# A change to a kernel

A Trainium2 kernel in Tile for eight cores. Each change is traced through the code before it is run; then its result is given, and at the end why.

## The inputs

From the reference program:

~~~python
D_MODEL = 1024
BATCH = 1
SEQ = 256
DEPTH = 2
N_MIXERS = 2
N_SSD_LAYERS = (DEPTH + 1) // 2
N_SC_LAYERS = DEPTH // 2
RMS_EPS = 1e-5
D_FF = 2816
SSD_EXPAND = 2
SSD_D_INNER = SSD_EXPAND * D_MODEL
SSD_HEAD_DIM = 64
SSD_N_HEADS = SSD_D_INNER // SSD_HEAD_DIM
SSD_N_GROUPS = 4
SSD_HEADS_PER_GROUP = SSD_N_HEADS // SSD_N_GROUPS
SSD_D_STATE = 128
SSD_CONV_W = 4
SSD_CHUNK = 128
SSD_CONV_DIM = SSD_D_INNER + 2 * SSD_N_GROUPS * SSD_D_STATE
SSD_IN_DIM = SSD_D_INNER + SSD_CONV_DIM + SSD_N_HEADS
SSD_DT_MIN = 1e-3
SSD_DT_MAX = 1e-1
SC_CONV_W = 3
kernel_name = "hybrid_ssd_shortconv_macaron"
_drawn_inputs = setup_float32
def setup_float32(seed: int = 0) -> dict:
    key = jax.random.key(0)
    ks = jax.random.split(key, 20)
    f32 = jnp.float32
    nrm = lambda k, shape, fan_in: jax.random.normal(k, shape, f32) * (fan_in ** -0.5)
    x = jax.random.normal(ks[0], (BATCH, SEQ, D_MODEL), f32)
    norm_w = 1.0 + 0.01 * jax.random.normal(ks[1], (DEPTH, 3, D_MODEL), f32)
    ffn_w_gate = nrm(ks[2], (DEPTH, 2, D_MODEL, D_FF), D_MODEL)
    ffn_w_up = nrm(ks[3], (DEPTH, 2, D_MODEL, D_FF), D_MODEL)
    ffn_w_down = nrm(ks[4], (DEPTH, 2, D_FF, D_MODEL), D_FF)
    ssd_w_in = nrm(ks[5], (N_SSD_LAYERS, D_MODEL, SSD_IN_DIM), D_MODEL)
    ssd_conv_w = nrm(ks[6], (N_SSD_LAYERS, SSD_CONV_W, SSD_CONV_DIM), SSD_CONV_W)
    ssd_conv_b = 0.01 * jax.random.normal(ks[7], (N_SSD_LAYERS, SSD_CONV_DIM), f32)
    dt0 = jnp.exp(jax.random.uniform(ks[8], (N_SSD_LAYERS, SSD_N_HEADS), f32)
                  * (math.log(SSD_DT_MAX) - math.log(SSD_DT_MIN)) + math.log(SSD_DT_MIN))
    ssd_dt_bias = dt0 + jnp.log(-jnp.expm1(-dt0))
    ssd_a_log = jnp.log(jax.random.uniform(ks[9], (N_SSD_LAYERS, SSD_N_HEADS), f32, 1.0, 16.0))
    ssd_d = 1.0 + 0.1 * jax.random.normal(ks[10], (N_SSD_LAYERS, SSD_N_HEADS), f32)
    ssd_norm_w = 1.0 + 0.01 * jax.random.normal(ks[11], (N_SSD_LAYERS, SSD_D_INNER), f32)
    ssd_w_out = nrm(ks[12], (N_SSD_LAYERS, SSD_D_INNER, D_MODEL), SSD_D_INNER)
    sc_w_in = nrm(ks[13], (N_SC_LAYERS, D_MODEL, 3 * D_MODEL), D_MODEL)
    sc_conv_w = nrm(ks[14], (N_SC_LAYERS, SC_CONV_W, D_MODEL), SC_CONV_W)
    sc_w_out = nrm(ks[15], (N_SC_LAYERS, D_MODEL, D_MODEL), D_MODEL)
    final_norm_w = 1.0 + 0.01 * jax.random.normal(ks[16], (D_MODEL,), f32)
    return {"x": x, "norm_w": norm_w, "ffn_w_gate": ffn_w_gate, "ffn_w_up": ffn_w_up,
            "ffn_w_down": ffn_w_down, "ssd_w_in": ssd_w_in, "ssd_conv_w": ssd_conv_w,
            "ssd_conv_b": ssd_conv_b, "ssd_dt_bias": ssd_dt_bias, "ssd_a_log": ssd_a_log,
            "ssd_d": ssd_d, "ssd_norm_w": ssd_norm_w, "ssd_w_out": ssd_w_out,
            "sc_w_in": sc_w_in, "sc_conv_w": sc_conv_w, "sc_w_out": sc_w_out,
            "final_norm_w": final_norm_w}
def setup_float32(seed=0):
    import zlib
    import numpy as np
    out = dict(_drawn_inputs(seed))
    spreads = {}
    factors = {'norm_w': 2.96,
     'ssd_conv_b': 4.222,
     'ssd_norm_w': 21.238,
     'final_norm_w': 32.724,
     'ssd_d': 8.0}
    for name, (base, spread) in spreads.items():
        noise = np.random.default_rng([zlib.crc32(name.encode()), seed]).standard_normal(out[name].shape)
        drawn = base * np.exp(spread * noise) if base else spread * noise
        out[name] = __import__('jax').numpy.asarray(drawn.astype(out[name].dtype))
    for name, factor in factors.items():
        out[name] = (out[name] * factor).astype(out[name].dtype)
    return out
def setup_inputs():
    return {k: jnp.asarray(v).astype(jnp.bfloat16) for k, v in setup_float32(0).items()}
~~~

## The kernel

This version passes the check below. Parts that the changes do not touch are left out, as marked.

~~~python
from concourse import mybir
import concourse.bass as bass
BF = mybir.dt.bfloat16
F32 = mybir.dt.float32
ALU = mybir.AluOpType
ACTF = mybir.ActivationFunctionType
ET = mybir.EngineType
D = 1024
FL = 352
EPS = 1e-5
SHARD = ("core_a", "core_b", "hbm")
def input_shard_spec():
    return {
        "ffn_w_gate": (None, None, None, SHARD),
        "ffn_w_up": (None, None, None, SHARD),
        "ffn_w_down": (None, None, SHARD, None),
        "ssd_w_out": (None, SHARD, None),
        "ssd_norm_w": (None, SHARD),
        "ssd_dt_bias": (None, SHARD),
        "ssd_a_log": (None, SHARD),
        "ssd_d": (None, SHARD),
        "sc_conv_w": (None, None, SHARD),
        "sc_w_out": (None, SHARD, None),
    }
def kernel(tc, ins, outs):
    nc = tc.nc
    with (
        tc.sbuf_pool(name="wts", bufs=1) as wp,
        tc.sbuf_pool(name="cst", bufs=1) as cp,
        tc.sbuf_pool(name="xch", bufs=1) as xp,
        tc.sbuf_pool(name="wrk", bufs=1) as sp,
        tc.psum_pool(name="ps", bufs=1) as pp,
    ):
        K = Kern(tc, nc, ins, outs, wp, cp, xp, sp, pp)
        K.build()
class Kern:
    def __init__(self, tc, nc, ins, outs, wp, cp, xp, sp, pp):
        self.tc, self.nc, self.ins, self.outs = tc, nc, ins, outs
        self.wp, self.cp, self.xp, self.sp, self.pp = wp, cp, xp, sp, pp
    def after(self, inst, anchors):
        for a in anchors:
            self.tc.add_manual_dep(inst.ins, a.ins.name,
                                   mybir.DependencyInfo(mybir.DependencyClass.Sync, mybir.DependencyReason.SCHED_ONLY),
                                   reason="keep the DMA queues free for the exchanges")
    def alloc(self):
        wp, cp = self.wp, self.cp
        self.wf = {}
        for i in range(4):
            self.wf[i] = (wp.tile([128, 8 * FL + 32], BF, name=f"wg{i}"), wp.tile([128, 8 * FL + 32], BF, name=f"wu{i}"),
                          wp.tile([128, 3, D], BF, name=f"wd{i}"))
        self.w_dt = wp.tile([128, 8, 4], BF, name="w_dt")
        self.w_xi = wp.tile([128, 8, 512], BF, name="w_xi")
        self.w_z = wp.tile([128, 8, 256], BF, name="w_z")
        self.w_so = wp.tile([128, 2, D], BF, name="w_so")
        self.w_sc = wp.tile([128, 8, 384], BF, name="w_sc")
        self.w_sco = wp.tile([128, D], BF, name="w_sco")
        self.stage = cp.tile([48, 128], BF, name="stage")
        self.stage2 = cp.tile([21, 128], BF, name="stage2")
        self.brow = cp.tile([128, 512], BF, name="brow")
        self.h4 = cp.tile([128, 3, 4], BF, name="h4")
        self.fw = cp.tile([128, D], BF, name="fw")
        self.xs = {(h, j): cp.tile([128, D], BF, name=f"xs{h}{j}") for h in range(2) for j in range(2)}
        self.xs_n = {0: 0, 1: 0}
    def ffn_pieces(self, i):
        ins, S = self.ins, self.nc.sync
# ... lines 66 to 78 left out
    def loads_early(self):
        nc, ins, xp = self.nc, self.ins, self.xp
        V = nc.vector
        x = ins["x"]
        self.xin = {h: xp.tile([128, D], BF, name=f"x0_{h}") for h in range(2)}
# ... lines 84 to 139 left out
    def loads_rows(self):
        gpl = (self.pid_pl // 2) * 128
        cw, st, P = self.ins["ssd_conv_w"][0], self.stage2, self.nc.gpsimd
        P.dma_start(out=st[0:8, :], in_=cw[:, bass.ds(self.pid_pl * 256, 256)].rearrange("k (c p) -> k c p", p=128))
        P.dma_start(out=st[8:12, :], in_=cw[:, bass.ds(gpl + 2048, 128)])
        P.dma_start(out=st[12:16, :], in_=cw[:, bass.ds(gpl + 2560, 128)])
        P.dma_start(out=st[16:19, :], in_=self.ins["sc_conv_w"][0])
        P.dma_start(out=st[19:21, :], in_=self.ins["ssd_norm_w"].rearrange("a (m p) -> (a m) p", p=128))
    def release(self, key, anchor):
        for p in self.queue.pop(key, []):
            self.after(p(), anchor)
    def consts_early(self):
        nc, cp = self.nc, self.cp
        V, P = nc.vector, nc.gpsimd
        identf = cp.tile([128, 128], F32, name="identf")
        P.memset(identf[:], 0.0)
        P.affine_select(out=identf[:], in_=identf[:], compare_op=ALU.not_equal, fill=1.0,
                        base=0, pattern=[[-1, 128]], channel_multiplier=1)
        self.ones_b = cp.tile([128, 128], BF, name="ones_b")
        V.memset(self.ones_b[:], 1.0)
        self.ones32 = cp.tile([128, 128], F32, name="ones32")
        V.memset(self.ones32[:], 1.0)
        self.mhalf = cp.tile([128, 1], F32, name="mhalf")
        V.memset(self.mhalf[:], -0.5)
        self.ident = cp.tile([128, 128], BF, name="ident")
        self.ident32 = cp.tile([128, 128], F32, name="ident32")
        self.identf = identf
    def consts_ident(self):
        V = self.nc.vector
        V.tensor_copy(self.ident[:], self.identf[:])
        V.tensor_scalar(self.ident32[:], self.identf[:], 32.0, None, ALU.mult)
    def consts_mid(self):
        nc, cp = self.nc, self.cp
        V, P = nc.vector, nc.gpsimd
        self.sel1 = cp.tile([128, 128], BF, name="sel1")
        self.selh = cp.tile([128, 128], BF, name="selh")
        self.selr = cp.tile([128, 128], BF, name="selr")
        for t in (self.sel1, self.selh, self.selr):
            V.memset(t[:], 0.0)
        with nc.allow_low_precision("one-hot sum"):
            V.tensor_reduce(out=self.sel1[:, 0:16], in_=self.ident.rearrange("p (r t) -> p t r", t=16),
                            axis=mybir.AxisListType.X, op=ALU.add)
        V.tensor_scalar(self.selh[:, 0:16], self.sel1[:, 0:16], 0.5, None, ALU.mult)
        V.tensor_copy(self.selr[:, 0:16], self.ident[:, 0:16])
        self.triu = cp.tile([128, 128], F32, name="triu")
        P.memset(self.triu[:], 1.0)
        P.affine_select(out=self.triu[:], in_=self.triu[:], compare_op=ALU.is_ge, fill=0.0,
                        base=0, pattern=[[1, 128]], channel_multiplier=-1)
        self.mneg = cp.tile([128, 128], BF, name="mneg")
        P.memset(self.mneg[:], 0.0)
        P.affine_select(out=self.mneg[:], in_=self.mneg[:], compare_op=ALU.is_ge, fill=-1e30,
                        base=0, pattern=[[1, 128]], channel_multiplier=-1)
        self.xpad = cp.tile([128, 2, 2, 2, 128], BF, name="xpad")
        self.xapad = cp.tile([128, 2, 2, 128], BF, name="xapad")
        P.memset(self.xpad[:], 0.0)
        P.memset(self.xapad[:], 0.0)
    def consts_norm(self):
        nc, cp = self.nc, self.cp
        ps = self.pp.tile([128, 48], BF, name="msc", tag="R1")
        nc.tensor.transpose(ps[:], self.stage[:], self.ident[0:48, 0:48])
        self.cols = cp.tile([128, 48], F32, name="cols")
        nc.vector.tensor_copy(self.cols[:], ps[:])
        self.nw = self.cols.rearrange("p (i k) -> p i k", k=8)
    def consts_cols(self):
        nc, cp = self.nc, self.cp
        V = nc.vector
        ps = self.pp.tile([128, 22], BF, name="msc2", tag="xt0")
        nc.tensor.transpose(ps[:, 0:21], self.stage2[:], self.ident[0:21, 0:21])
        self.cols2 = cp.tile([128, 24], F32, name="cols2")
        V.tensor_copy(self.cols2[:, 0:21], ps[:, 0:21])
        self.cdx = cp.tile([128, 4, 2, 128], BF, name="cdx")
        self.cdb = cp.tile([128, 4, 2, 128], BF, name="cdb")
        self.cds = cp.tile([128, 3, 128], BF, name="cds")
    def diag_x(self, ks):
        for k in ks:
            for c in range(2):
                self.nc.scalar.activation(self.cdx[:, k, c, :], self.ident[:], ACTF.Copy, scale=self.cols2[:, k * 2 + c:k * 2 + c + 1])
    def diag_b(self):
        for k in range(4):
            for c in range(2):
                self.nc.gpsimd.tensor_scalar(self.cdb[:, k, c, :], self.ident[:], self.cols2[:, 8 + 4 * c + k:9 + 4 * c + k], None, ALU.mult)
    def consts_pool(self):
        P, cp = self.nc.gpsimd, self.cp
        idv = self.identf.rearrange("p (a b t) -> p a b t", b=2, t=16)
        self.pairm = cp.tile([128, 128], BF, name="pairmb")
# ... lines 225 to 227 left out
        self.triub = cp.tile([128, 128], BF, name="triub")
        P.tensor_copy(self.triub[:], self.triu[:])
        self.ntriub = cp.tile([128, 128], BF, name="ntriub")
        P.tensor_scalar(self.ntriub[:], self.triu[:], -1.0, None, ALU.mult)
        self.up = cp.tile([128, 4, 3 + 256], BF, name="up")
        P.memset(self.up[:, :, 0:3], 0.0)
        self.cup = cp.tile([128, 2 + 256], BF, name="cup")
        P.memset(self.cup[:, 0:2], 0.0)
    def consts_ssd(self):
        nc, cp = self.nc, self.cp
        V, A = nc.vector, nc.scalar
        self.h4f = cp.tile([128, 3, 4], F32, name="h4f")
        V.tensor_copy(self.h4f[:], self.h4[:])
        self.dh = cp.tile([128, 4], F32, name="dh")
        V.tensor_scalar(self.dh[:], self.h4f[:, 2, :], 0.5, None, ALU.mult)
        self.na = cp.tile([128, 4], F32, name="na")
        A.activation(self.na[:], self.h4f[:, 1, :], ACTF.Exp)
    def consts_late(self):
        for k in range(3):
            self.nc.vector.tensor_scalar(self.cds[:, k, :], self.ident[:], self.cols2[:, 16 + k:17 + k], None, ALU.mult)
    def scale_wso(self):
        for m in range(2):
            w = self.w_so[:, m, :]
            self.nc.gpsimd.tensor_scalar(w, w, self.cols2[:, 19 + m:20 + m], None, ALU.mult)
    def warm(self, n, tag):
        T = self.nc.tensor
        ps = self.pp.tile([128, 128], F32, name="warm", tag=tag)
        for _ in range(n):
            T.matmul(ps[:], self.ones_b[:], self.ones_b[:], start=True, stop=True)
    def T(self, h, i):
        self.T_sq(h, i)
        self.T_pe(h, i)
        self.T_ev(h, i)
    def T_sq(self, h, i):
        if i > 0:
            self.cc.wait_inc(*self.pend_x.pop(h), acquire=[self.xin[h][:]])
        self.sq_act(h)
        self.sq_inv(h)
    def sq_act(self, h):
        nc, sp = self.nc, self.sp
        self.s1 = sp.tile([128, 1], F32, name="ss1", tag=f"ss1{h}")
        j1 = sp.tile([128, D], BF, name="j1", tag="j1")
        nc.scalar.activation(j1[:], self.xin[h][:], ACTF.Square, accum_out=self.s1[:])
    def sq_inv(self, h):
        nc, sp = self.nc, self.sp
        iv = sp.tile([128, 1], F32, name="inv", tag=f"inv{h}")
        st = sp.tile([128, 1], F32, name="sst", tag=f"sst{h}")
        nc.gpsimd.tensor_scalar(st[:], self.s1[:], float(D * EPS), None, ALU.add)
        nc.gpsimd.tensor_tensor(out=iv[:], in0=st[:], in1=self.mhalf[:], op=ALU.pow)
        self.inv[h] = iv
    def T_pe(self, h, i):
        nc, sp, pp = self.nc, self.sp, self.pp
        xin = self.xin[h]
        pz = pp.tile([128, 2, 128], BF, name="xTz_ps", tag="R0")
        p0 = pp.tile([128, 4, 128], BF, name="xT0_ps", tag="xt0")
        p1 = pp.tile([128, 2, 128], BF, name="xT1_ps", tag="xt1")
        for k in range(8):
            out = pz[:, k, :] if k < 2 else p0[:, k - 2, :] if k < 6 else p1[:, k - 6, :]
            nc.tensor.transpose(out, xin[:, k * 128:(k + 1) * 128], self.ident[:])
        self.tp[h] = (pz, p0, p1)
    def T_ev(self, h, i):
        nc, sp, pp = self.nc, self.sp, self.pp
        xin = self.xin[h]
        pz, p0, p1 = self.tp[h]
        xT = sp.tile([128, 8, 128], BF, name="xT", tag=f"xT{h}")
        for k in (0, 2, 4):
            src = pz[:] if k == 0 else p0[:, k - 2:k, :]
            nc.vector.tensor_tensor(out=xT[:, k:k + 2, :], in0=src,
                                    in1=self.nw[:, i, k:k + 2].unsqueeze(2).to_broadcast([128, 2, 128]), op=ALU.mult)
        for k in (6, 7):
            nc.scalar.activation(xT[:, k, :], p1[:, k - 6, :], ACTF.Copy, scale=self.nw[:, i, k:k + 1])
        self.xT[h] = xT
    def IB(self, h):
        self.IB_dg(h)
        self.IB_mm(h)
    def IB_dg(self, h):
        self.dg = self.sp.tile([128, 128], F32, name="dg", tag="dg")
        self.nc.vector.tensor_scalar(self.dg[:], self.ident32[:], self.inv[h][:], None, ALU.mult)
    def IB_mm(self, h):
        nc, sp, pp = self.nc, self.sp, self.pp
        ib = pp.tile([128, 128], F32, name="ib", tag="xt1")
        nc.tensor.matmul(ib[:], self.ones32[:], self.dg[:], start=True, stop=True)
        ibs = sp.tile([128, 128], F32, name="ibs", tag=f"ibs{h}")
        nc.scalar.copy(ibs[:], ib[:])
        self.ib[h] = ibs
    KO = tuple(range(8))
    def proj(self, out, w, c0, xT):
        for j, k in enumerate(self.KO):
            self.nc.tensor.matmul(out, w[:, k, c0:c0 + 128], xT[:, k, :], start=j == 0, stop=j == 7)
    def fproj(self, out, w, c0, xT):
        for j, k in enumerate(self.KO):
            self.nc.tensor.matmul(out, w[:, k * FL + c0:k * FL + c0 + 128], xT[:, k, :], start=j == 0, stop=j == 7)
    def gate(self, h, f):
        gp = self.pp.tile([128, 3, 128], F32, name="gp", tag="X")
        g = self.wf[f][0]
        self.IB_dg(h)
        for k in range(8):
            if k == 6:
                self.IB_mm(h)
            for m in range(3):
                self.nc.tensor.matmul(gp[:, m, :], g[:, k * FL + m * 128:k * FL + m * 128 + 128], self.xT[h][:, k, :],
                                      start=k == 0 and m == 0, stop=k == 7, skip_group_check=True)
        self.gp = gp
    def silu(self, h):
        nc, sp = self.nc, self.sp
        gs = sp.tile([128, 3, 128], F32, name="gs", tag="gs")
        nc.vector.tensor_tensor(out=gs[:], in0=self.gp[:], in1=self.ib[h].unsqueeze(1).to_broadcast([128, 3, 128]), op=ALU.mult)
        sg = sp.tile([128, 3, 128], F32, name="sg", tag="sg")
        nc.scalar.activation(sg[:], gs[:], ACTF.Silu)
        self.sg[h] = sg
    def upp(self, h, f):
        nc, sp, pp = self.nc, self.sp, self.pp
        u = self.wf[f][1]
        u01 = pp.tile([128, 2, 128], F32, name="u01", tag="Y")
        u2 = pp.tile([128, 128], F32, name="u2", tag="D1")
        for m in range(2):
            self.fproj(u01[:, m, :], u, m * 128, self.xT[h])
        self.fproj(u2[:], u, 256, self.xT[h])
        si = sp.tile([128, 3, 128], F32, name="si", tag="si")
        aT = sp.tile([128, 3, 128], BF, name="aT", tag=f"aT{h}")
        V = nc.vector
        V.tensor_tensor(out=si[:, 0:2, :], in0=self.sg[h][:, 0:2, :], in1=self.ib[h].unsqueeze(1).to_broadcast([128, 2, 128]), op=ALU.mult)
        V.tensor_tensor(out=si[:, 2, :], in0=self.sg[h][:, 2, :], in1=self.ib[h][:], op=ALU.mult)
        V.tensor_tensor(out=aT[:, 0:2, :], in0=u01[:], in1=si[:, 0:2, :], op=ALU.mult)
        V.tensor_tensor(out=aT[:, 2, :], in0=u2[:], in1=si[:, 2, :], op=ALU.mult)
        self.aT[h] = aT
    def down(self, h, f, step):
        aT, wd = self.aT[h], self.wf[f][2]
        self.out_mm([(aT[:, 0, :], wd[:, 0, :]), (aT[:, 1, :], wd[:, 1, :]), (aT[0:96, 2, :], wd[0:96, 2, :])])
    def outproj(self, h, step, pairs, extra=None):
        self.out_mm(pairs)
        self.out_ev(h, step, extra)
    def out_mm(self, pairs):
        nc, pp = self.nc, self.pp
        n = len(pairs)
        self.dp = [pp.tile([128, 512], F32, name=f"dp{j}", tag=f"D{j}") for j in range(2)]
        for j in range(2):
            for q, (a, wt) in enumerate(pairs):
                nc.tensor.matmul(self.dp[j][:], a, wt[:, j * 512:(j + 1) * 512], start=q == 0, stop=q == n - 1)
    def out_ev(self, h, step, extra=None):
        nc, sp = self.nc, self.sp
        w = D + (2 if extra is not None else 0)
        pay = sp.tile([128, D + 2], BF, name="pay", tag=f"pay{h}")[:, 0:w]
        last = [nc.vector.tensor_copy(pay[:, 0:512], self.dp[0][:]),
                nc.scalar.copy(pay[:, 512:1024], self.dp[1][:])]
        if extra is not None:
            ex = extra()
            nc.vector.tensor_copy(pay[:, D:D + 1], ex)
            nc.vector.tensor_tensor(out=pay[:, D + 1:D + 2], in0=ex, in1=pay[:, D:D + 1], op=ALU.subtract)
        rv = self.rbuf[step, h]
        s = self.sems.pop()
        inc = self.cc.remote_dma_broadcast_einops(rv[:], pay, remote_sem=s, rearrange="R (S t) f -> S (R t) f")
        self.pend_r[h] = (s, inc)
        self.release(("send", step, h), last)
    def gnorm(self, h):
        nc, sp, pp = self.nc, self.sp, self.pp
        rv = self.rbuf[1, h]
        self.cc.wait_inc(*self.pend_r.pop(h), acquire=[rv[:]])
        pr = pp.tile([128, 1], F32, name="pr", tag="xt1")
        for e in range(2):
            nc.tensor.matmul(pr[:], self.pairm[:], rv[:, D + e:D + e + 1], start=e == 0, stop=e == 1)
        st = sp.tile([128, 1], F32, name="gst", tag=f"gst{h}")
        nc.vector.tensor_scalar(st[:], pr[:], float(512 * EPS), 1.0 / 512, ALU.add, ALU.mult)
        iv = sp.tile([128, 1], F32, name="giv", tag=f"giv{h}")
        nc.gpsimd.tensor_tensor(out=iv[:], in0=st[:], in1=self.mhalf[:], op=ALU.pow)
        self.giv[h] = iv
    def gsel(self, h):
        self.sels[h] = self.sp.tile([128, 128], BF, name="sels", tag=f"sels{h}")
        self.nc.vector.tensor_scalar(self.sels[h][:], self.sel1[:], self.giv[h][:], None, ALU.mult)
    def red(self, h, step):
        self.red_mm(h, step)
        self.red_ev(h, step)
    def red_pre(self, h, full=False):
        nc, pp = self.nc, self.pp
        xo = self.xs[h, self.xs_n[h]]
        rp1 = pp.tile([128, 512], F32, name="rp1", tag="R1")
        nc.tensor.matmul(rp1[:], self.selr[:], xo[:, 512:1024], start=True, stop=False)
        self.pre[h] = rp1
    def red_mm(self, h, step, act=False):
        nc, pp = self.nc, self.pp
        rv = self.rbuf[step, h]
        sel = self.sel1 if step == 4 else self.selh
        if h not in self.pre:
            self.red_pre(h)
        rp0 = pp.tile([128, 512], F32, name="rp0", tag="R0")
        rp1 = self.pre.pop(h)
        if act:
            nc.tensor.matmul(rp0[:], self.selr[:], self.xs[h, self.xs_n[h]][:, 0:512], start=True, stop=False)
        if step == 1:
            sel = self.sels[h]
        else:
            self.cc.wait_inc(*self.pend_r.pop(h), acquire=[rv[:]])
        nc.tensor.matmul(rp0[:], sel[:], rv[:, 0:512], start=not act, stop=True)
        nc.tensor.matmul(rp1[:], sel[:], rv[:, 512:1024], start=False, stop=True)
        self.rp = (rp0, rp1)
    def red_ev(self, h, step, act=False):
        nc, rp = self.nc, self.rp
        j = self.xs_n[h]
        xo, xn = self.xs[h, j], self.xs[h, 1 - j]
        self.xs_n[h] = 1 - j
        if act:
            a = nc.scalar.copy(xn[0:16, 0:512], rp[0][0:16, :])
        else:
            a = nc.vector.tensor_tensor(out=xn[0:16, 0:512], in0=rp[0][0:16, :], in1=xo[0:16, 0:512], op=ALU.add)
        last = [a, nc.scalar.copy(xn[0:16, 512:1024], rp[1][0:16, :])]
        xb = self.gbuf[step, h]
        s = self.sems.pop()
        inc = self.cc.remote_dma_broadcast_einops(xb[:], xn[0:16, :], remote_sem=s, repeat="R t f -> S (R t) f")
        self.pend_x[h] = (s, inc)
        self.xin[h] = xb
        self.release(("gath", step, h), last)
    def s_dt(self, h):
        nc, sp, pp = self.nc, self.sp, self.pp
        T, xT = nc.tensor, self.xT[h]
        dp = pp.tile([128, 4], F32, name="dtp", tag="D1")
        xb = pp.tile([128, 2, 128], F32, name="xb", tag="R0" if h else "X")
        for k in range(8):
            for m in range(2):
                T.matmul(xb[:, m, :], self.w_xi[:, k, 256 + m * 128:384 + m * 128], xT[:, k, :],
                         start=k == 0 and m == 0, stop=k == 7, skip_group_check=True)
            T.matmul(dp[:], xT[:, k, :], self.w_dt[:, k, :], start=k == 0, stop=k == 7)
        self.xb[h], self.dtp[h] = xb, dp
    def s_xz(self, h):
        pp, xT = self.pp, self.xT[h]
        self.xx[h] = pp.tile([128, 2, 128], F32, name="xx", tag="xt0" if h else "Y")
        self.zp[h] = pp.tile([128, 2, 128], F32, name="zp", tag="D0")
        for m in range(2):
            self.proj(self.xx[h][:, m, :], self.w_xi, m * 128, xT)
        for m in range(2):
            self.proj(self.zp[h][:, m, :], self.w_z, m * 128, xT)
    def s_soft(self, h):
        sp, V, A = self.sp, self.nc.vector, self.nc.scalar
        i32 = sp.tile([128, 1], F32, name="i32", tag=f"i32{h}")
        V.tensor_scalar(i32[:], self.inv[h][:], 32.0, None, ALU.mult)
        dv = sp.tile([128, 4], F32, name="dv", tag=f"dv{h}")
        V.scalar_tensor_tensor(out=dv[:], in0=self.dtp[h][:], scalar=i32[:], in1=self.h4f[:, 0, :], op0=ALU.mult, op1=ALU.add)
        na = sp.tile([128, 4], F32, name="nab", tag=f"nab{h}")
        V.scalar_tensor_tensor(out=na[:], in0=dv[:], scalar=-1.0, in1=dv[:], op0=ALU.mult, op1=ALU.min)
        e1 = sp.tile([128, 4], F32, name="e1", tag=f"e1{h}")
        A.activation(e1[:], na[:], ACTF.Exp)
        l1 = sp.tile([128, 4], F32, name="l1", tag=f"l1{h}")
        A.activation(l1[:], e1[:], ACTF.Ln, bias=1.0)
        self.dvv[h], self.l1[h] = dv, l1
    def s_up(self, h, part):
        lo = 3 + h * 128
        src = self.xx[h] if part == 0 else self.xb[h]
        self.nc.vector.tensor_tensor(out=self.up[:, 2 * part:2 * part + 2, lo:lo + 128], in0=src[:],
                                     in1=self.ib[h].unsqueeze(1).to_broadcast([128, 2, 128]), op=ALU.mult)
    def s_dec(self, h):
        sp, V = self.sp, self.nc.vector
        dt = sp.tile([128, 4], F32, name="dt", tag=f"dt{h}")
        V.scalar_tensor_tensor(out=dt[:], in0=self.dvv[h][:], scalar=0.0, in1=self.l1[h][:], op0=ALU.max, op1=ALU.add)
        ac = sp.tile([128, 4], F32, name="ac", tag=f"ac{h}")
        V.scalar_tensor_tensor(out=ac[:], in0=dt[:], scalar=-1.0, in1=self.na[:], op0=ALU.mult, op1=ALU.mult)
        ah = sp.tile([128, 2, 4], BF, name="ah", tag=f"ah{h}")
        V.tensor_copy(ah[:, 0, :], ac[:])
        V.tensor_tensor(out=ah[:, 1, :], in0=ac[:], in1=ah[:, 0, :], op=ALU.subtract)
        hd = sp.tile([128, 4], F32, name="hd", tag=f"hd{h}")
        V.tensor_scalar(hd[:], dt[:], 0.5, None, ALU.mult)
        self.hd[h], self.ah[h] = hd, ah
    def s_zs(self, h):
        zs = self.sp.tile([128, 2, 128], F32, name="zs", tag=("sct1", "si")[h])
        self.nc.vector.tensor_tensor(out=zs[:], in0=self.zp[h][:], in1=self.ib[h].unsqueeze(1).to_broadcast([128, 2, 128]), op=ALU.mult)
        self.zs[h] = zs
    def s_cum(self, h):
        T, ah = self.nc.tensor, self.ah[h]
        ab = self.pp.tile([128, 4, 128], F32, name="ab", tag="D1" if h else "R1")
        for q in range(4):
            for e in range(2):
                T.matmul(ab[:, q, :], ah[:, e, q:q + 1].to_broadcast([128, 128]), self.triub[:],
                         start=q == 0 and e == 0, stop=False, skip_group_check=True)
        self.abp[h] = ab
    def s_E(self):
        self.E = self.sp.tile([128, 4, 128], BF, name="E", tag="E")
        self.nc.scalar.activation(self.E[:], self.abp[1][:], ACTF.Exp)
    def s_mask(self, h):
        T, ab, ah = self.nc.tensor, self.abp[h], self.ah[h]
        for e in range(2):
            T.matmul(ab[:], self.ntriub[:], ah[:, e, :].unsqueeze(2).to_broadcast([128, 4, 128]), start=False, stop=False, skip_group_check=True)
        T.matmul(ab[:], self.ident[:], self.mneg.unsqueeze(1).to_broadcast([128, 4, 128]), start=False, stop=True, skip_group_check=True)
    def s_bc(self, h):
        T, o = self.nc.tensor, h * 128
        bc = self.pp.tile([128, 2, 128], F32, name="bcp", tag="R0" if h else "X")
        for c in range(2):
            for k in range(4):
                T.matmul(bc[:, c, :], self.cdb[:, k, c, :], self.up[:, 2 + c, o + k:o + k + 128], start=k == 0, stop=False)
            T.matmul(bc[:, c, :], self.brow[:, 256 + c * 128:384 + c * 128], self.ones_b[:], start=False, stop=True)
        self.bcp[h] = bc
    def s_xc(self, h):
        T, o = self.nc.tensor, h * 128
        xc = self.pp.tile([128, 256], F32, name="xc", tag="xt0" if h else "Y")
        for c in range(2):
            for k in range(4):
                T.matmul(xc[:, c * 128:(c + 1) * 128], self.up[:, c, o + k:o + k + 128], self.cdx[:, k, c, :],
                         start=(c == 0 and k == 0), stop=False, skip_group_check=True)
        T.matmul(xc[:], self.ones_b[:], self.brow[:, 0:256], start=False, stop=True, skip_group_check=True)
        self.xc[h] = xc
    def s_act(self, h):
        sp, A = self.sp, self.nc.scalar
        self.bt[h] = sp.tile([128, 2, 128], F32, name="bt", tag=f"bt{h}")
        A.activation(self.bt[h][:], self.bcp[h][:], ACTF.Tanh, scale=0.5)
        self.xt[h] = sp.tile([128, 256], F32, name="xt", tag=f"xt{h}")
        A.activation(self.xt[h][:], self.xc[h][:], ACTF.Tanh, scale=0.5)
        self.Lm[h] = sp.tile([128, 4, 128], BF, name="L", tag=f"L{h}")
        A.activation(self.Lm[h][:], self.abp[h][:], ACTF.Exp)
    def s_zt(self, h):
        self.zt[h] = self.sp.tile([128, 2, 128], F32, name="zt", tag=("gs", "sg")[h])
        self.nc.scalar.activation(self.zt[h][:], self.zs[h][:], ACTF.Tanh, scale=0.5)
    def s_x2(self, h):
        sp, V, P = self.sp, self.nc.vector, self.nc.gpsimd
        V.scalar_tensor_tensor(out=self.B2[:, h], in0=self.bt[h][:], scalar=1.0, in1=self.bcp[h][:], op0=ALU.add, op1=ALU.mult)
        x2 = sp.tile([128, 4, 64], F32, name="x2", tag=("j1", "x2")[h])
        V.scalar_tensor_tensor(out=x2.rearrange("p a b -> p (a b)"), in0=self.xt[h][:], scalar=1.0, in1=self.xc[h][:], op0=ALU.add, op1=ALU.mult)
        for e in range(2):
            V.tensor_tensor(out=self.xpad[:, h, :, e, e * 64:e * 64 + 64], in0=x2[:, e::2, :],
                            in1=self.hd[h][:, e::2].unsqueeze(2).to_broadcast([128, 2, 64]), op=ALU.mult)
        xD = sp.tile([128, 4, 64], BF, name="xD", tag=f"xD{h}")
        P.tensor_tensor(out=xD[:], in0=x2[:], in1=self.dh.unsqueeze(2).to_broadcast([128, 4, 64]), op=ALU.mult)
        if h == 0:
            for e in range(2):
                P.tensor_tensor(out=self.xapad[:, :, e, e * 64:e * 64 + 64], in0=self.xpad[:, 0, :, e, e * 64:e * 64 + 64],
                                in1=self.Lm[0][:, e::2, 127:128].to_broadcast([128, 2, 64]), op=ALU.mult)
        self.xD[h] = xD
    def s_score(self, h):
        nc, sp, pp = self.nc, self.sp, self.pp
        V, A, T = nc.vector, nc.scalar, nc.tensor
        nb = 1 + h
        cbp = pp.tile([128, nb, 128], F32, name="cbp", tag="X")
        for b in range(nb):
            T.matmul(cbp[:, b, :], self.B2[:, b, 0, :], self.B2[:, h, 1, :], start=True, stop=True)
        cb = sp.tile([128, nb, 128], BF, name="cb", tag=f"cb{h}")
        A.activation(cb[:], cbp[:], ACTF.Copy, scale=0.25)
        M = sp.tile([128, 4, 128], BF, name="M", tag=f"M{h}")
        V.tensor_tensor(out=M[:], in0=self.Lm[h][:], in1=cb[:, h, :].unsqueeze(1).to_broadcast([128, 4, 128]), op=ALU.mult)
        if h == 1:
            self.Mo = sp.tile([128, 4, 128], BF, name="Mo", tag="Mo")
            V.tensor_tensor(out=self.Mo[:], in0=self.E[:], in1=cb[:, 0, :].unsqueeze(1).to_broadcast([128, 4, 128]), op=ALU.mult)
        self.M[h] = M
    def s_z2(self, h):
        self.z2[h] = self.sp.tile([128, 2, 128], F32, name="z2", tag=f"bt{h}")
        self.nc.vector.scalar_tensor_tensor(out=self.z2[h][:], in0=self.zt[h][:], scalar=1.0, in1=self.zs[h][:], op0=ALU.add, op1=ALU.mult)
    def s_y(self, h):
        nc, sp, pp = self.nc, self.sp, self.pp
        V, T = nc.vector, nc.tensor
        yp = pp.tile([128, 2, 128], F32, name="yp", tag="Y")
        for p in range(2):
            T.matmul(yp[:, p, :], self.xD[h][:, 2 * p:2 * p + 2, :].rearrange("p a b -> p (a b)"), self.ident[:], start=True, stop=False)
            for e in range(2):
                T.matmul(yp[:, p, :], self.xpad[:, h, p, e, :], self.M[h][:, 2 * p + e, :], start=False, stop=h == 0 and e == 1)
            if h == 1:
                for e in range(2):
                    T.matmul(yp[:, p, :], self.xapad[:, p, e, :], self.Mo[:, 2 * p + e, :], start=False, stop=e == 1)
        gT = sp.tile([128, 2, 128], BF, name="gT", tag=f"gT{h}")
        V.scalar_tensor_tensor(out=gT[:], in0=yp[:], scalar=0.5, in1=self.z2[h][:], op0=ALU.mult, op1=ALU.mult)
        gq = sp.tile([128, 2, 128], BF, name="gq", tag=f"gq{h}")
        V.tensor_tensor(out=gq[:], in0=gT[:], in1=gT[:], op=ALU.mult)
        self.gT[h], self.gq[h] = gT, gq
    def ssd5(self, h):
        T = self.nc.tensor
        gT, gq = self.gT[h], self.gq[h]
        def rowsq():
            sq = self.pp.tile([128, 1], F32, name="sq", tag="R0")
            for p in range(2):
                T.matmul(sq[:], gq[:, p, :], self.ones_b[:, 0:1], start=p == 0, stop=p == 1)
            return sq[:]
        self.outproj(h, 1, [(gT[:, p, :], self.w_so[:, p, :]) for p in range(2)], extra=rowsq)
    def SC_a(self, h):
        pp = self.pp
        self.sc12 = pp.tile([128, 2, 128], F32, name="sc12", tag="X")
        self.sc0 = pp.tile([128, 128], F32, name="sc0", tag="Y")
        self.IB_dg(h)
        for k in range(8):
            if k == 6:
                self.IB_mm(h)
            for m in (1, 2, 0):
                out = self.sc0[:] if m == 0 else self.sc12[:, m - 1, :]
                self.nc.tensor.matmul(out, self.w_sc[:, k, m * 128:m * 128 + 128], self.xT[h][:, k, :],
                                      start=k == 0 and m != 2, stop=k == 7, skip_group_check=True)
    def SC_ev(self, h):
        sp, V, ib = self.sp, self.nc.vector, self.ib[h]
        t1 = sp.tile([128, 2, 128], F32, name="sct1", tag="sct1")
        V.tensor_tensor(out=t1[:], in0=self.sc12[:], in1=ib.unsqueeze(1).to_broadcast([128, 2, 128]), op=ALU.mult)
        V.tensor_tensor(out=self.cup[:, 2 + h * 128:2 + h * 128 + 128], in0=t1[:, 0, :], in1=t1[:, 1, :], op=ALU.mult)
        self.bg = sp.tile([128, 128], F32, name="sct0", tag="sct0")
        V.tensor_tensor(out=self.bg[:], in0=self.sc0[:], in1=ib[:], op=ALU.mult)
    def SC_b(self, h, o, i):
        nc, sp, pp = self.nc, self.sp, self.pp
        c0 = h * 128
        vp = pp.tile([128, 128], F32, name="vp", tag="X")
        for k in range(3):
            nc.tensor.matmul(vp[:], self.cds[:, k, :], self.cup[:, c0 + k:c0 + k + 128], start=k == 0, stop=k == 2)
        bv = sp.tile([128, 128], BF, name="bv", tag="bv")
        nc.vector.tensor_tensor(out=bv[:], in0=vp[:], in1=self.bg[:], op=ALU.mult)
        self.out_mm([(bv[:], self.w_sco[:])])
        self.then_T(h, 4, o, i, late=i == 4)
    def final(self, h):
        nc, sp = self.nc, self.sp
        V, P = nc.vector, nc.gpsimd
        xin = self.xin[h]
        C = 576
        self.cc.wait_inc(*self.pend_x.pop(h), acquire=[xin[:]])
        s1 = sp.tile([128, 1], F32, name="ss1", tag=f"ss1{h}")
        s2 = sp.tile([128, 1], F32, name="ss2", tag=f"ss2{h}")
        j1 = sp.tile([128, D], BF, name="j1", tag="j1")
        nc.scalar.activation(j1[:, 0:C], xin[:, 0:C], ACTF.Square, accum_out=s1[:])
        V.scalar_tensor_tensor(out=j1[:, C:], in0=xin[:, C:], scalar=1.0, in1=xin[:, C:],
                               op0=ALU.mult, op1=ALU.mult, accum_out=s2[:])
        xl = sp.tile([128, 8, 128], BF, name="xl", tag="xT0").rearrange("p a b -> p (a b)").bitcast(F32)
        xr = sp.tile([128, 8, 128], BF, name="xr", tag="xT1").rearrange("p a b -> p (a b)").bitcast(F32)
        P.tensor_tensor(out=xr[:, 0:384], in0=xin[:, 640:1024], in1=self.fw[:, 640:1024], op=ALU.mult)
        st = sp.tile([128, 1], F32, name="sst", tag=f"sst{h}")
        V.tensor_scalar(st[:], s1[:], s2[:], float(D * EPS), ALU.add, ALU.add)
        iv = sp.tile([128, 1], F32, name="inv", tag=f"inv{h}")
        P.tensor_tensor(out=iv[:], in0=st[:], in1=self.mhalf[:], op=ALU.pow)
        V.tensor_tensor(out=xl, in0=xin[:, 0:512], in1=self.fw[:, 0:512], op=ALU.mult)
        V.tensor_tensor(out=xr[:, 384:512], in0=xin[:, 512:640], in1=self.fw[:, 512:640], op=ALU.mult)
        y = sp.tile([128, D + 2], BF, name="yo", tag=f"pay{h}")[:, 0:D]
        V.tensor_scalar(y[:, 0:512], xl, iv[:], None, ALU.mult)
        nc.scalar.activation(y[:, 640:1024], xr[:, 0:384], ACTF.Copy, scale=iv[:])
        V.tensor_scalar(y[:, 512:640], xr[:, 384:512], iv[:], None, ALU.mult)
        rows = slice(h * 128, (h + 1) * 128)
        nc.sync.dma_start(out=self.outs[0][0, rows, 0:512], in_=y[:, 0:512])
        (nc.scalar if h else nc.sync).dma_start(out=self.outs[0][0, rows, 512:1024], in_=y[:, 512:1024])
    def build(self):
        tc, nc, xp = self.tc, self.nc, self.xp
        self.rbuf, self.gbuf = {}, {}
        self.xT, self.inv, self.ib, self.sg, self.aT = {}, {}, {}, {}, {}
        self.pend_r, self.pend_x = {}, {}
        self.pre = {}
        self.tp, self.ab, self.L, self.dv = {}, {}, {}, {}
        for n in ("hd ah gT gq xb dtp xx zp dvv l1 zs zt abp bcp xc bt xt Lm xD M z2 giv sels").split():
            setattr(self, n, {})
        shared = []
        for st in range(6):
            for h in range(2):
                w = D + (2 if st == 1 else 0)
                self.rbuf[st, h] = xp.tile([128, w], BF, name=f"rb{st}{h}")
                self.gbuf[st, h] = xp.tile([128, D], BF, name=f"gb{st}{h}")
# ... lines 666 to 672 left out
    def program(self):
        nc = self.nc
        A = nc.scalar
        self.consts_early()
        self.loads_early()
        A.preload_act_table_set("silu_and_others")
        self.warm(22, "X")
        self.consts_norm()
# ... lines 681 to 683 left out
        self.consts_mid()
        self.gate(0, 0)
        self.T(1, 0)
        self.consts_pool()
        self.B2 = self.cp.tile([128, 2, 2, 128], BF, name="B2")
# ... lines 689 to 691 left out
        self.out_ev(0, 0)
        self.gate(1, 0)
        self.red_mm(0, 0)
        self.silu(1)
        self.red_ev(0, 0)
        self.upp(1, 0)
        self.consts_cols()
        self.down(1, 0, 0)
        self.T_sq(0, 1)
        self.out_ev(1, 0)
        self.T_pe(0, 1)
        self.red_pre(1)
        self.T_ev(0, 1)
        self.diag_b()
        A.preload_act_table_set("natural_log_exp_and_others")
        self.consts_ssd()
        self.IB_dg(0)
        self.diag_x((0, 1))
        self.s_dt(0)
        self.IB_mm(0)
        self.red_mm(1, 0)
        self.s_soft(0)
        self.red_ev(1, 0)
        self.s_xz(0)
        self.s_up(0, 1)
        self.s_dec(0)
        self.s_up(0, 0)
        self.s_cum(0)
        self.s_zs(0)
        self.diag_x((2, 3))
        self.T_sq(1, 1)
        self.s_bc(0)
        self.s_xc(0)
        self.s_mask(0)
        self.T_pe(1, 1)
        self.T_ev(1, 1)
        self.s_dt(1)
        self.IB(1)
        self.s_soft(1)
        self.s_xz(1)
        A.preload_act_table_set("exp_and_others")
        self.scale_wso()
        self.s_act(0)
        self.s_zt(0)
        self.s_dec(1)
        self.s_up(1, 1)
        self.s_cum(1)
        self.s_up(1, 0)
        self.s_bc(1)
        self.s_x2(0)
        self.s_score(0)
        self.s_E()
        self.s_z2(0)
        self.s_xc(1)
        self.s_mask(1)
        self.s_zs(1)
        self.s_y(0)
        self.s_act(1)
        self.s_zt(1)
        self.s_x2(1)
        self.ssd5(0)
        self.s_score(1)
        self.s_z2(1)
        self.s_y(1)
        A.preload_act_table_set("silu_and_others")
        self.gnorm(0)
        self.ssd5(1)
        self.gsel(0)
        self.red(0, 1)
        self.gnorm(1)
        self.gsel(1)
        self.T_sq(0, 2)
        self.red(1, 1)
        self.T_pe(0, 2)
        self.T_ev(0, 2)
        self.gate(0, 1)
        self.silu(0)
        self.upp(0, 1)
        self.down(0, 1, 2)
        self.then_T(0, 2, 1, 2)
        self.ffn(1, 1, 2)
        self.consts_late()
# ... lines 774 to 785 left out
        self.ffn(0, 3, 5)
        nc.vector.tensor_scalar(self.fw[:], self.fw[:], 32.0, None, ALU.mult)
        self.ffn(1, 3, 5)
        self.final(0)
        self.red(1, 5)
        self.final(1)
    def ffn(self, h, f, st):
        o = 1 - h
        prev = st - 1 if h == 0 else st
        self.gate(h, f)
        self.red_mm(o, prev)
        self.silu(h)
        self.red_ev(o, prev)
        self.upp(h, f)
        self.down(h, f, st)
        self.then_T(h, st, o, prev + 1)
    def then_T(self, h, st, o, i, late=False):
        if i < 6:
            if late:
                self.out_ev(h, st)
                self.T_sq(o, i)
            else:
                self.T_sq(o, i)
                self.out_ev(h, st)
            self.T_pe(o, i)
            self.red_pre(h)
            self.T_ev(o, i)
        else:
            self.out_ev(h, st)
~~~

## The check

Each version is built for the chip and then run in the instruction-level simulator with its race detector on. The run must end, and the outputs must be finite and agree with the reference within bounds. A version can fail by a data race, a semaphore race, a deadlock, NaN or inf, wrong values, a read of memory that it has not written, or a refusal by the build. The simulator fills memory that was never written with NaN and refuses most reads of bytes that still belong to an earlier tile. Tile gives a tile its slot at its first write; tiles of one tag take their slots in the order in which the code first writes them, while other ready work may be reordered; a deadlock over slots is found when the kernel is built. The race detector takes semaphore waits and drains, with what follows from them, as order. Queue order serves between TensorE's matmuls and transposes, except in the row-tile case below; on another engine it does not order a compute instruction's write after an earlier compute instruction's read, whatever the distance. It also counts as data races, when nothing orders them, two engines on one PSUM bank and 32-partition quadrant, reads included; two matmuls from different row tiles of one tiling mode into one bank and quadrant; and two Pool instructions in which different Q7 cores both read or both write the same 16 partitions, the cores being counted from each operand's start partition. A wait on an engine's compute instruction covers its earlier compute instructions. Most reads of SBUF or PSUM bytes last written under another tensor's name are refused, padding included.

## Change 1, to the kernel above

~~~diff
--- before.py
+++ after.py
@@ -213,7 +213,7 @@
     def diag_x(self, ks):
         for k in ks:
             for c in range(2):
-                self.nc.scalar.activation(self.cdx[:, k, c, :], self.ident[:], ACTF.Copy, scale=self.cols2[:, k * 2 + c:k * 2 + c + 1])
+                self.nc.vector.tensor_scalar(self.cdx[:, k, c, :], self.ident[:], self.cols2[:, k * 2 + c:k * 2 + c + 1], None, ALU.mult)
     def diag_b(self):
         for k in range(4):
             for c in range(2):
@@ -248,7 +248,7 @@
     def scale_wso(self):
         for m in range(2):
             w = self.w_so[:, m, :]
-            self.nc.gpsimd.tensor_scalar(w, w, self.cols2[:, 19 + m:20 + m], None, ALU.mult)
+            self.nc.vector.tensor_scalar(w, w, self.cols2[:, 19 + m:20 + m], None, ALU.mult)
     def warm(self, n, tag):
         T = self.nc.tensor
         ps = self.pp.tile([128, 128], F32, name="warm", tag=tag)
@@ -355,15 +355,17 @@
         aT, wd = self.aT[h], self.wf[f][2]
         self.out_mm([(aT[:, 0, :], wd[:, 0, :]), (aT[:, 1, :], wd[:, 1, :]), (aT[0:96, 2, :], wd[0:96, 2, :])])
     def outproj(self, h, step, pairs, extra=None):
-        self.out_mm(pairs)
+        self.out_mm(pairs, extra)
         self.out_ev(h, step, extra)
-    def out_mm(self, pairs):
+    def out_mm(self, pairs, extra=None):
         nc, pp = self.nc, self.pp
         n = len(pairs)
         self.dp = [pp.tile([128, 512], F32, name=f"dp{j}", tag=f"D{j}") for j in range(2)]
         for j in range(2):
             for q, (a, wt) in enumerate(pairs):
                 nc.tensor.matmul(self.dp[j][:], a, wt[:, j * 512:(j + 1) * 512], start=q == 0, stop=q == n - 1)
+            if j == 0 and extra is not None:
+                self.ex = extra()
     def out_ev(self, h, step, extra=None):
         nc, sp = self.nc, self.sp
         w = D + (2 if extra is not None else 0)
@@ -371,7 +373,7 @@
         last = [nc.vector.tensor_copy(pay[:, 0:512], self.dp[0][:]),
                 nc.scalar.copy(pay[:, 512:1024], self.dp[1][:])]
         if extra is not None:
-            ex = extra()
+            ex = self.ex
             nc.vector.tensor_copy(pay[:, D:D + 1], ex)
             nc.vector.tensor_tensor(out=pay[:, D + 1:D + 2], in0=ex, in1=pay[:, D:D + 1], op=ALU.subtract)
         rv = self.rbuf[step, h]
@@ -447,14 +449,15 @@
                          start=k == 0 and m == 0, stop=k == 7, skip_group_check=True)
             T.matmul(dp[:], xT[:, k, :], self.w_dt[:, k, :], start=k == 0, stop=k == 7)
         self.xb[h], self.dtp[h] = xb, dp
-    def s_xz(self, h):
+    def s_x(self, h):
         pp, xT = self.pp, self.xT[h]
         self.xx[h] = pp.tile([128, 2, 128], F32, name="xx", tag="xt0" if h else "Y")
-        self.zp[h] = pp.tile([128, 2, 128], F32, name="zp", tag="D0")
         for m in range(2):
             self.proj(self.xx[h][:, m, :], self.w_xi, m * 128, xT)
+    def s_z(self, h):
+        self.zp[h] = self.pp.tile([128, 2, 128], F32, name="zp", tag="D0")
         for m in range(2):
-            self.proj(self.zp[h][:, m, :], self.w_z, m * 128, xT)
+            self.proj(self.zp[h][:, m, :], self.w_z, m * 128, self.xT[h])
     def s_soft(self, h):
         sp, V, A = self.sp, self.nc.vector, self.nc.scalar
         i32 = sp.tile([128, 1], F32, name="i32", tag=f"i32{h}")
@@ -538,16 +541,18 @@
         V.scalar_tensor_tensor(out=self.B2[:, h], in0=self.bt[h][:], scalar=1.0, in1=self.bcp[h][:], op0=ALU.add, op1=ALU.mult)
         x2 = sp.tile([128, 4, 64], F32, name="x2", tag=("j1", "x2")[h])
         V.scalar_tensor_tensor(out=x2.rearrange("p a b -> p (a b)"), in0=self.xt[h][:], scalar=1.0, in1=self.xc[h][:], op0=ALU.add, op1=ALU.mult)
+        self.x2[h] = x2
+        self.xD[h] = xD = sp.tile([128, 4, 64], BF, name="xD", tag=f"xD{h}")
+        P.tensor_tensor(out=xD[:], in0=x2[:], in1=self.dh.unsqueeze(2).to_broadcast([128, 4, 64]), op=ALU.mult)
+    def s_xp(self, h):
+        V, P = self.nc.vector, self.nc.gpsimd
         for e in range(2):
-            V.tensor_tensor(out=self.xpad[:, h, :, e, e * 64:e * 64 + 64], in0=x2[:, e::2, :],
+            V.tensor_tensor(out=self.xpad[:, h, :, e, e * 64:e * 64 + 64], in0=self.x2[h][:, e::2, :],
                             in1=self.hd[h][:, e::2].unsqueeze(2).to_broadcast([128, 2, 64]), op=ALU.mult)
-        xD = sp.tile([128, 4, 64], BF, name="xD", tag=f"xD{h}")
-        P.tensor_tensor(out=xD[:], in0=x2[:], in1=self.dh.unsqueeze(2).to_broadcast([128, 4, 64]), op=ALU.mult)
         if h == 0:
             for e in range(2):
                 P.tensor_tensor(out=self.xapad[:, :, e, e * 64:e * 64 + 64], in0=self.xpad[:, 0, :, e, e * 64:e * 64 + 64],
                                 in1=self.Lm[0][:, e::2, 127:128].to_broadcast([128, 2, 64]), op=ALU.mult)
-        self.xD[h] = xD
     def s_score(self, h):
         nc, sp, pp = self.nc, self.sp, self.pp
         V, A, T = nc.vector, nc.scalar, nc.tensor
@@ -655,7 +660,7 @@
         self.pend_r, self.pend_x = {}, {}
         self.pre = {}
         self.tp, self.ab, self.L, self.dv = {}, {}, {}, {}
-        for n in ("hd ah gT gq xb dtp xx zp dvv l1 zs zt abp bcp xc bt xt Lm xD M z2 giv sels").split():
+        for n in ("hd ah x2 gT gq xb dtp xx zp dvv l1 zs zt abp bcp xc bt xt Lm xD M z2 giv sels").split():
             setattr(self, n, {})
         shared = []
         for st in range(6):
@@ -696,6 +701,7 @@
         self.red_ev(0, 0)
         self.upp(1, 0)
         self.consts_cols()
+        self.diag_x((0, 1))
         self.down(1, 0, 0)
         self.T_sq(0, 1)
         self.out_ev(1, 0)
@@ -706,67 +712,69 @@
         A.preload_act_table_set("natural_log_exp_and_others")
         self.consts_ssd()
         self.IB_dg(0)
-        self.diag_x((0, 1))
         self.s_dt(0)
         self.IB_mm(0)
         self.red_mm(1, 0)
+        self.diag_x((2, 3))
         self.s_soft(0)
         self.red_ev(1, 0)
-        self.s_xz(0)
+        self.s_x(0)
+        self.s_z(0)
         self.s_up(0, 1)
         self.s_dec(0)
         self.s_up(0, 0)
-        self.s_cum(0)
         self.s_zs(0)
-        self.diag_x((2, 3))
         self.T_sq(1, 1)
-        self.s_bc(0)
-        self.s_xc(0)
-        self.s_mask(0)
         self.T_pe(1, 1)
         self.T_ev(1, 1)
         self.s_dt(1)
         self.IB(1)
         self.s_soft(1)
-        self.s_xz(1)
         A.preload_act_table_set("exp_and_others")
+        self.s_cum(0)
+        self.s_bc(0)
+        self.s_xc(0)
+        self.s_mask(0)
         self.scale_wso()
         self.s_act(0)
         self.s_zt(0)
         self.s_dec(1)
         self.s_up(1, 1)
+        self.s_x(1)
+        self.s_x2(0)
+        self.s_score(0)
+        self.s_xp(0)
+        self.s_z2(0)
         self.s_cum(1)
         self.s_up(1, 0)
+        self.s_E()
+        self.s_y(0)
         self.s_bc(1)
-        self.s_x2(0)
-        self.s_score(0)
-        self.s_E()
-        self.s_z2(0)
+        self.s_mask(1)
+        self.ssd5(0)
         self.s_xc(1)
-        self.s_mask(1)
+        self.s_z(1)
+        self.s_act(1)
+        self.s_x2(1)
+        self.s_xp(1)
         self.s_zs(1)
-        self.s_y(0)
-        self.s_act(1)
+        self.s_score(1)
         self.s_zt(1)
-        self.s_x2(1)
-        self.ssd5(0)
-        self.s_score(1)
+        self.gnorm(0)
         self.s_z2(1)
         self.s_y(1)
-        A.preload_act_table_set("silu_and_others")
-        self.gnorm(0)
-        self.ssd5(1)
         self.gsel(0)
         self.red(0, 1)
-        self.gnorm(1)
-        self.gsel(1)
-        self.T_sq(0, 2)
-        self.red(1, 1)
-        self.T_pe(0, 2)
-        self.T_ev(0, 2)
+        A.preload_act_table_set("silu_and_others")
+        self.ssd5(1)
+        self.T(0, 2)
+        self.gate(0, 1)
         self.gate(0, 1)
         self.silu(0)
+        self.gnorm(1)
         self.upp(0, 1)
+        self.gsel(1)
+        self.red(1, 1)
         self.down(0, 1, 2)
         self.then_T(0, 2, 1, 2)
         self.ffn(1, 1, 2)
~~~

### Trace

1. Hunks in order.
 - `diag_x`: ScalarE to VectorE, writing `cdx`.
 - `scale_wso`: Pool to VectorE, in place on `w_so`.
 - `outproj`/`out_mm`/`out_ev`: the row-sum matmuls into `sq` (tag R0) now come between `dp0` (D0) and `dp1` (D1).
 - `s_xz` splits into `s_x` (Y or xt0) and `s_z` (D0).
 - `s_x2` splits: `s_xp` writes `xpad` and `xapad`; `x2` is kept in a dict.
 - `program`: both `diag_x` calls move earlier; `s_cum(0)`, `s_bc(0)`, `s_xc(0)`, `s_mask(0)` move later; `ssd5(0)` precedes `s_act(1)`; `red(0,1)` precedes `ssd5(1)`; `gate(0, 1)` appears twice; `gnorm(1)`, `gsel(1)`, `red(1, 1)` move behind or around `upp(0, 1)`.

2. `diag_x` operands. `tensor_scalar` takes `ident` (BF, SBUF) and `cols2[:, k*2+c]`, a [128,1] F32 scalar, as `consts_late` does on VectorE. The Trainium skill's VectorE page allows a [P,1] scalar at its own dtype. `consts_cols` creates `cdx` and writes `cols2[:, 0:21]`; the first `diag_x((0, 1))` stands just after it and reads columns 0 to 3, the second columns 4 to 7. All eight blocks precede `s_xc(0)`. This closes.

3. `scale_wso`. Columns 19 and 20 of `cols2` lie inside 0:21. The input and output have identical addresses, and the call keeps its place before the first `w_so` read in `ssd5(0)`. The load of `w_so` is in left-out lines, but the access does not move in the code relative to it. Changing the engine leaves Tile to order the write before PE reads it.

4. `self.ex`. With `extra` given, the pass j=0 calls `rowsq`, which writes `sq` with p=0 `start=True` and p=1 `stop=True`, and `out_ev` reads it before any other `outproj`. `down` and `SC_b` pass no extra, and their `out_ev` calls have extra None. `sq` is in another bank than `dp0` and `dp1`. The `subtract` has one PSUM input (`ex`) and one SBUF input (`pay`), so it respects the single-PSUM-input limit.

5. PSUM slots from `s_dt(0)` to `s_y(0)`, one slot per tag.
 - D1: `dtp0`, read by `s_soft(0)`; `dtp1`, read by `s_soft(1)`; then `ab1`.
 - X: `xb0`, read by `s_up(0,1)`; `bc0`, last read in `s_x2(0)`; then `cbp0`.
 - Y: `xx0`, read by `s_up(0,0)`; `xc0`, last read in `s_x2(0)`; then `yp0`.
 - R0: `rp0`; `pz` of `T_pe(1,1)`; `xb1`, read by `s_up(1,1)`; then `bc1`.
 - xt0: `p0`; `xx1`, read by `s_up(1,0)`; then `xc1`.
 - R1: `rp1`, then `ab0`, read by `s_act(0)`.
 - D0: `zp0`, read by `s_zs(0)`.
 Every former tile's last reader stands before its successor's first write.

6. The tight place is `ssd5(0)`. `sq` needs R0, held by `bc1`; its readers, in `s_act(1)` and `s_x2(1)`, come later in the code. `dp1` needs D1, held by `ab1`; its last reader, the `Lm[1]` Exp in `s_act(1)`, also comes later. Is there a cycle?
 - `bc1` is released by `bt[1]` (Tanh of `bcp`) and by the `B2[:, 1]` product. Those need only `bc1` and `bt[1]`; neither needs `xc1`, `dp` or `sq`.
 - `ab1` is released by `s_E` and `Lm[1]`. Both need matmuls of `s_cum(1)` and `s_mask(1)`, written before `ssd5(0)`. `Lm[1]` goes into tag L1, otherwise unused.
 - The `xt[1]` Tanh sits between `bt[1]` and `Lm[1]` in ACT code order and needs `s_xc(1)`, PE code after `ssd5(0)`. `s_xc(1)` needs xt0, free after `s_up(1,0)`, plus `cdx`, `up`, `brow`: nothing of `ssd5(0)`.
 So the dependency graph has no cycle. Strict code order on PE and ACT would stall, but only first writes within one tag are fixed; other ready work may pass. `bt[1]`, `B2`, `s_xc(1)` and `Lm[1]` are ready and belong to other tags, so they can go ahead of the blocked `sq`, `dp1` and the `pay` copies. The suspicion closes on that, with a residual about how the scheduler treats it.

7. After it, D0: `zp1` follows `dp0`, which is read by the first `pay` copy and waits on nothing later. `zs1` (si) is then read by `s_zt(1)` and `s_z2(1)`. Y: `yp0` is read in `s_y(0)`, then `yp1`. X: `cbp0`, then `cbp1`. xt1: `ib` of h=1, then `pr`. R0: `sq0`, `rp0` of `red(0,1)`, `sq1`, `pz`; each is read before the next.

8. SBUF tags. `x2[0]` has tag j1 (1024 bytes in a 2048-byte slot), last read by `s_xp(0)` or the Pool `xD`; the next j1 is in `T_sq(0, 2)`, much later. `z2` reuses `bt0` after `B2[:, 0]` has read it, likewise `bt1`. `zt0` (gs) and `zt1` (sg) are read by `s_z2` before `silu(0)` writes those tags.

9. Values in the convolution and scan. `s_bc(0)` and `s_xc(0)` read columns 0 to 130 of `up`; `s_up(1, *)` writes 131 to 258, so moving them apart changes nothing. `s_bc(1)` follows `s_up(1,1)`, and `s_xc(1)` follows `s_up(1,0)`. `s_E` still reads `ab1` after `s_cum(1)` and before `s_mask(1)`; the PSUM page allows a synchronised read in mid-group, and the tracked WAR holds the mask back. `s_xp(0)` precedes `s_y(0)`, and `xapad` is written before `s_y(1)`.

10. Doubled `gate(0, 1)`. The first `gp` has no reader; its release depends on its 24 matmuls and the second takes X afterwards. Its first matmul has `start=True`, clearing the bank's bits, so nothing of the first run is added in. `dg`, `ib` and `ibs0` are rewritten with equal values, and `silu` uses the second set. This costs time only.

11. Exchanges. `gnorm(0)` pops `pend_r[0]` set by `ssd5(0)`; `red(0, 1)` uses `sels[0]` from `gsel(0)` and sets `pend_x[0]`, popped by `T(0, 2)`. `ssd5(1)` sets `pend_r[1]`, popped by `gnorm(1)`; `gsel(1)` precedes `red(1, 1)`, whose `pend_x[1]` `then_T(0, 2, 1, 2)` pops. Four semaphores are popped as before, one per transfer, in one order on all cores. Each send precedes its wait. Banks: `red(1,1)` takes R1 after `rp1` of `red(0,1)` and R0 after `pz`, both evacuated; `down` takes D1 after `u2` was read.

12. `release(("gath", 1, 1), ...)` now comes after `gate(0, 1)` and `upp(0, 1)`, where before it came ahead of them. Which loads are queued under that key is left out, so nothing is concluded.

13. ACT tables: both Tanh of `s_zt(1)` and `s_act(1)` precede the silu preload in code, and `s_soft(1)` precedes the exp preload. The skill states that a load is placed before each activation needing one, so order affects only time.

14. No printed line yields a fault. The riskiest new access is `dp1`/`sq` taking D1 and R0 ahead of `s_act(1)`; it closes because `bt[1]`, `B2` and `Lm[1]` depend on nothing in `ssd5(0)`. A slot deadlock at build would be the likeliest failure, then a load released too late. The forecast is a pass.

Verdict before the run: it passes the check (chance of passing: 77 in 100).

### Result

The version deadlocked.

~~~text
concourse.bass_interp.DeadlockException: Deadlock detected!
Tile sq_869 (needed by I-870, InstMatmult from kernel.py::596) is waiting for a slot of tag 'R0' of pool 'ps' (bufs=1); all of that tag's slots are held by bcp_851.
If the tiles on a line above must be live at the same time, raise bufs= for their tag or give some of them another tag.
Core 0, ins I-871, InstMatmult from kernel.py::596 deadlocked waiting for instruction I-870, InstMatmult from kernel.py::596 to start in instruction I-871
Core 0, ins I-872, InstMatmult from kernel.py::366 deadlocked waiting for instruction I-871, InstMatmult from kernel.py::596 to start in instruction I-872
Core 0, ins I-873, InstMatmult from kernel.py::366 deadlocked waiting for instruction I-872, InstMatmult from kernel.py::366 to start in instruction I-873
Core 0, ins I-876, InstTensorCopy from kernel.py::374 deadlocked waiting for instruction I-873, InstMatmult from kernel.py::366 to complete in instruction I-876
Core 0, ins I-877, InstTensorCopy from kernel.py::377 deadlocked waiting for instruction I-871, InstMatmult from kernel.py::596 to complete in instruction I-877
Core 0, ins I-878, InstTensorTensor from kernel.py::378 deadlocked waiting for instruction I-877, InstTensorCopy from kernel.py::377 to complete in instruction I-878
Core 0, ins I-879, InstRemoteDMABroadcastHostgenTriggerAnt from kernel.py::381 deadlocked waiting for instruction I-877, InstTensorCopy from kernel.py::377 to complete in instruction I-879
Core 0, ins I-879, InstRemoteDMABroadcastHostgenTriggerAnt from kernel.py::381 deadlocked waiting for instruction I-876, InstTensorCopy from kernel.py::374 to complete in instruction I-879
Core 0, ins I-879, InstRemoteDMABroadcastHostgenTriggerAnt from kernel.py::381 deadlocked waiting for instruction I-878, InstTensorTensor from kernel.py::378 to complete in instruction I-879
Core 0, ins I-880, InstDMACopy from kernels/tile_ow
~~~

## Trying a fix

`sq_869`, first written by I-870 in `rowsq` of `ssd5(0)`, needs R0's only slot, held by `bcp_851` of `s_bc(1)`. The readers that free it stand later, in `s_act(1)` and `s_x2(1)`. I-872, the first `dp1` matmul, waits for I-871 to start although it writes another bank: the matmuls keep code order, so `s_xc(1)` is behind the blocked `sq`. The ACT and VectorE readers were likely held behind the `pay` copies too; the cut message does not show them. The moved `self.ssd5(0)` set this off. D1 repeats the slip: `dp1` needs `ab1`'s slot before `Lm[1]` has read it. A repair must place both tiles' readers first. `s_z(1)` must stay behind `ssd5(0)`, or D0 would repeat it: `dp0` would want `zp1`'s slot before `s_zs(1)`.

~~~diff
--- before.py
+++ after.py
@@ -752,9 +752,9 @@
         self.s_bc(1)
         self.s_mask(1)
-        self.ssd5(0)
         self.s_xc(1)
-        self.s_z(1)
         self.s_act(1)
         self.s_x2(1)
+        self.ssd5(0)
+        self.s_z(1)
         self.s_xp(1)
         self.s_zs(1)
~~~

In code order, `bc1`, `ab1` and `xc1` are now fully read before `ssd5(0)` claims R0 and D1, and `dp0` is copied out before `zp1` takes D0. Every later printed PSUM claim also follows its predecessor's last reader. The doubled `gate(0, 1)` leaves an unread `gp`, as `warm` does. The main risk is hidden: a load released under a left-out key, such as `("gath", 1, 1)`, may now come after the code that reads its weights. Chance of passing: 77 in 100.

The patched version passed the check.

The pass confirms that the new order builds and runs clean in the simulator; it was not run on a chip. The patch cures the fault, though R0 and D1 were not tested apart. It gives up `ssd5(0)` ahead of `s_xc(1)`, `s_act(1)` and `s_x2(1)`. "A repair must place both tiles' readers first" is too strong: tags whose earlier tiles have been read by then, such as X for `sq` and R1 for `ab1`, could serve. So is "`s_z(1)` must stay behind": `s_zs(1)` could also move ahead.

## Why change 1 failed

The rule is the check's own: tiles of one tag are first written in code order, and with `bufs=1` a slot must be read out before its next tile starts. Other ready work did not pass here: the message shows I-871 and I-872 each waiting for the matmul before it to start. Before the change, `s_act(1)` and `s_x2(1)` preceded `ssd5(0)`, so R0 and D1 had been read out when `sq` and `dp1` claimed them.

On a chip. The build stops while the instructions are being ordered, so no program exists and nothing reaches a chip.

The trace in hindsight. Step 6 went wrong. It found both held tags and even wrote "Strict code order on PE and ACT would stall", then closed on "other ready work may pass". That took it for granted that the build would move `bt[1]`, `B2`, `s_xc(1)` and `Lm[1]` past blocked instructions of their own engines.

Under strict code order on PE and ACT, the printed order was enough to raise the fault: `self.ssd5(0)` precedes `self.s_act(1)` and `self.s_x2(1)`, while `tag="R0" if h else "X"` and `tag="D1" if h else "R1"` put `bc1` and `ab1` into banks that `ssd5(0)` needs. The patched version puts `s_act(1)` and `s_x2(1)` back ahead of `ssd5(0)` and passes. Step 14 repeats the assumption, though it rightly ranks a slot deadlock as the likeliest failure.

Step 6 also says that `s_E` needs the matmuls of `s_mask(1)`. It needs only those of `s_cum(1)` and reads `ab1` before the mask, as step 9 has it, though the deadlock does not turn on this.

To carry over. When a stage is moved ahead in a kernel with single-slot tags whose engines keep code order, check that every tile holding a tag it needs has its last reader earlier in the code; a later reader that is merely independent is not enough if it sits behind the moved stage's blocked instructions on its own engine.
